# A change to a kernel

A Trainium2 kernel in raw Bass. Each change is traced through the code before it is run; then its result is given, and at the end why.

## The inputs

From the reference program:

~~~python
D_MODEL = 1024
BATCH = 1
SEQ = 512
DEPTH = 1
D_MIX = D_MODEL
D_REC = D_MIX // 2
D_ATT = D_MIX - D_REC
N_LRU_BLOCKS = 8
LRU_BLOCK = D_REC // N_LRU_BLOCKS
LRU_C = 8.0
CONV_WIDTH = 4
HEAD_DIM = 64
N_HEADS = D_ATT // HEAD_DIM
DILATED_PATTERNS = ((128, 1), (512, 4), (2048, 16))
ROPE_THETA = 10000.0
NORM_EPS = 1e-6
NEG_INF = -1e30
D_IN_PROJ = 2 * D_REC + 4 * D_ATT
SPLIT_IDX = (D_REC, 2 * D_REC, 2 * D_REC + D_ATT, 2 * D_REC + 2 * D_ATT, 2 * D_REC + 3 * D_ATT)
GRID_W = 64
CTX_LEN = 256
N_BRANCH = 3
BRANCH_WIDTH = D_MODEL // 2
POOL_WINDOWS = (2, 4, 8, 16)
POOL_GROUPS = len(POOL_WINDOWS)
POOL_GROUP_DIM = BRANCH_WIDTH // POOL_GROUPS
DIFF_HEAD_DIM = 64
DIFF_HEADS = BRANCH_WIDTH // (2 * DIFF_HEAD_DIM)
DIFF_V_DIM = 2 * DIFF_HEAD_DIM
DIFF_QK_WIDTH = DIFF_HEADS * 2 * DIFF_HEAD_DIM
DIFF_V_WIDTH = DIFF_HEADS * DIFF_V_DIM
ROPE_AXIS_FREQS = DIFF_HEAD_DIM // 4
Q_BLOCK = 128
RWKV_HEAD = 64
RWKV_HEADS = BRANCH_WIDTH // RWKV_HEAD
DECAY_LORA = 64
def setup_inputs(seed=0):
    out = dict(first_inputs(seed))
    for name, value in second_inputs(seed + 1).items():
        if name != "x":
            out[name + "_2"] = value
    return out
def setup_inputs(seed=0):
    import zlib
    import numpy as np
    out = dict(_drawn_inputs(seed))
    spreads = {}
    factors = {'conv_b': 3.531,
     'b_rg_a': 8.0,
     'b_rg_x': 8.0,
     'norm1_g_2': 4.24,
     'norm2_g_2': 3.234,
     'pool_scale_2': 3.405,
     'q_norm_g_2': 8.0,
     'k_norm_g_2': 8.0,
     'lambda_qk_2': 4.548,
     'subln_g_2': 27.596,
     'decay_w2_2': 6.55,
     'aaa_a0_2': 2.711,
     'aaa_a2_2': 3.628,
     'k_k_2': 22.417,
     'k_a_2': 3.399,
     'gn_w_2': 43.028,
     'gn_b_2': 64.0}
    for name, (base, spread) in spreads.items():
        noise = np.random.default_rng([zlib.crc32(name.encode()), seed]).standard_normal(out[name].shape)
        drawn = base * np.exp(spread * noise) if base else spread * noise
        out[name] = jnp.asarray(drawn.astype(out[name].dtype))
    for name, factor in factors.items():
        out[name] = (out[name] * factor).astype(out[name].dtype)
    return out
~~~

## The kernel

This version passes the check below. Parts that the changes do not touch are left out, as marked.

~~~python
import math
from contextlib import ExitStack
import numpy as np
import concourse.bass as bass
from concourse import mybir
F = mybir.dt.float32
I32 = mybir.dt.int32
U32 = mybir.dt.uint32
ALU = mybir.AluOpType
ACT = mybir.ActivationFunctionType
AX = mybir.AxisListType.X
D = 1024
# ... lines 13 to 60 left out
    def up(self, *name):
        self.n += 16
        self.at[name] = self.n
        return self.sem, 16
# ... lines 65 to 72 left out
    def wait_ge(self, *tokens):
        for sem, value in tokens:
            if value > self.seen.get(id(sem), 0):
                self.seen[id(sem)] = value
                self.e.wait_ge(sem, value)
# ... lines 78 to 101 left out
    def dma(self, out, in_, signal):
        self.e.dma_start(out, in_).then_inc(*signal)
# ... lines 104 to 155 left out
    def take(self, ring, *name):
        i = self.turn.get(ring, 0)
        self.turn[ring] = i + 1
        banks = ring[i % len(ring)]
        banks = banks if isinstance(banks, tuple) else (banks,)
        tokens = [t for b in banks if self.who[b] is not None for t in self.freed.get(self.who[b], ())]
        for b in banks:
            self.who[b] = name
        if len(banks) == 1:
            self.place[name] = self.tile[:, banks[0], :]
        else:
            self.place[name] = self.tile[:, banks[0]:banks[-1] + 1, :].rearrange("p a b -> p (a b)")
        return tokens
# ... lines 169 to 192 left out
            a = a.bitcast(dt)
        if dims:
            names = " ".join(dims)
            a = a.rearrange(f"p ({names}) -> p {names}", **dims)
        return a
def bc(ap, n):
    return ap.unsqueeze(2).broadcast_to([128, ap.shape[1], n])
def bm(ap, n):
    return ap.unsqueeze(1).broadcast_to([128, n, ap.shape[1]])
ALL8 = (0, 1, 2, 3, 4, 5, 6, 7)
MBANK = (7,)
GBANK = (5,)
BRBANK = (0, 1, 3, 4, 5, 7)
LBANK = (0, 1, 2, 3, 4, 5, 6)
ABANK = (0, 1, 2, 3, 4)
OBANK = (5, 6)
SPAIR = ((0, 1), (2, 3))
TPAIR = ((4, 5),)
YBANK = (6,)
XBANK = (7,)
class Stream:
    def __init__(self, bufs, counts, order):
        self.bufs, self.counts = bufs, counts
        self.slot = {c: n % len(bufs) for n, c in enumerate(order)}
        self.before = {c: order[n - len(bufs)] for n, c in enumerate(order) if n >= len(bufs)}
    def buf(self, c):
        return self.bufs[self.slot[c]]
    def count(self, c):
        return self.counts[self.slot[c]]
    def landed(self, c):
        return self.count(c)["w", c]
MAIN_CHUNKS = [0, 1, 2, 3, 6, 7, 8, 9, 10, 11, 4, 5, *range(14, 24), 12, 13, 24, 25, *range(26, 34), *range(40, 45)]
def gate_steps(order):
    busy = [i for i, s in enumerate(order) if s[0] not in ("f", "end")]
    share = [0] * len(order)
    for i in busy:
        share[i] = 2 if i < WOVEN or i > busy[-1] - 2 * WOVEN else 1
    total, out, done = sum(share), [], 0
    for i in range(len(order)):
        n = round(192 * sum(share[:i + 1]) / total)
        out.append(n - done)
        done = n
    return out
def build(nc, T_):
    def internal(name, shape, dt=F):
        return nc.dram_tensor(name, shape, dt, kind="Internal").ap()
    mods1 = internal("mods1", (3072,))
    mods2 = internal("mods2", (2, 6144))
    xd = internal("xd", (128, 4096))
    kd = [internal(f"kd{i}", (128, w)) for i, w in enumerate((2048, 3072, 3072))]
    gd = internal("gd", (24, 128, 512))
    brd = internal("brd", (2, 128, 2048))
    fd = internal("fd", (S, D))
    idxd = internal("idxd", (128 * NB, 1), I32)
    yd = internal("yd", (128 * NB, D))
    ydv = yd.rearrange("(r b) d -> r b d", b=NB)
    out_d = T_["out"].rearrange("o (t p) d -> p (o t) d", p=128)
    x_in = T_["x"].rearrange("o (t p) d -> p (o t) d", p=128)
    ctx_in = T_["ctx_2"].rearrange("o (t p) d -> p (o t) d", p=128)
    fdv = fd.rearrange("(t p) d -> p t d", p=128)
    ctx = ExitStack()
    with ctx:
        A_ = ctx.enter_context(nc.sbuf_tensor("arena", [128, NCOL], F))
        PSUM = ctx.enter_context(nc.psum_tensor("psum", [128, 8, 512], F))
        def sem(n):
            return ctx.enter_context(nc.semaphore(n))
        T, V, A, G, Y = Line(sem("s_pe"), False), Line(sem("s_dve"), True), Line(sem("s_act"), True), \
            Line(sem("s_pool"), True), Line(sem("s_sp"), False)
        ps = Psum(PSUM)
        counts = []
        def dma(name):
            counts.append(Count(sem("d_" + name)))
            return counts[-1]
        d_par, d_cst, d_x, d_bias, d_lnc, d_pos, d_wbd, d_na = [
            dma(n) for n in ("par", "cst", "x", "bias", "lnc", "pos", "wbd", "na")]
        d_mod = [dma(f"mod{i}") for i in range(3)]
        d_g1, d_n1, d_n3, d_tb, d_xd, d_br, d_rw, d_gn, d_i0, d_y0 = [
            dma(n) for n in ("g1", "n1", "n3", "tb", "xd", "br", "rw", "gn", "i0", "y0")]
        d_xb, d_re0, d_re1, d_rt, d_fd, d_sc, d_ix, d_rc = [
            dma(n) for n in ("xb", "re0", "re1", "rt", "fd", "sc", "ix", "rc")]
        d_xg, d_yo = [dma("xg0"), dma("xg1")], [dma("yo0"), dma("yo1")]
        d_xgo, d_yoo = [dma("xgo0"), dma("xgo1")], [dma("yoo0"), dma("yoo1")]
        d_sp, d_kr, d_gw = [dma(f"sp{i}") for i in range(3)], [dma("kr0"), dma("kr1")], [dma(f"gw{i}") for i in range(3)]
        d_gs, d_gl = dma("gs"), [dma(f"gl{i}") for i in range(8)]
        d_y12, d_out = [dma(f"y12_{i}") for i in range(4)], dma("out")
        ar = Arena(A_, NCOL)
        wbufs = [ar.get(4096) for _ in range(3)]
        W = Stream(wbufs, [dma(f"w{i}") for i in range(3)], MAIN_CHUNKS)
        cst, par, eps = ar.get(NCONST), ar.get(NPARAM), ar.get(4)
        cs, lamc, iov, iovn = ar.get(256, k=8, v=32), ar.get(1), ar.get(16, I32), ar.get(1, I32)
        C = {n: cst[:, a:b] for n, (a, b) in CONSTS.items()}
        P = {n: par[:, a:b] for n, (a, b) in COLS.items()}
        ident, ones = C["ident"], C["ones"]
        mark0 = ar.top
        X, HT = ar.get(4096, t=4, d=1024), ar.get(4096, k=8, s=512)
        base = ar.top
        r0 = ar.get(4096)
        sg = r0[:, 0:24]
        bias = ar.get(512)
        mrow = [ar.get(512) for _ in range(3)]
        small1, sq1 = ar.get(64), ar.get(1024)
        mods = small1[:, 40:56]
        ht1 = [r0[:, 1024 * i:1024 * (i + 1)] for i in range(4)]
        XA, XC = ar.get(2064, m=4, s=516), ar.get(2048, m=4, s=512)
        dead = Arena(A_, 0, ar.top)
        GA, QT, KT = [ar.get(2048, m=4, s=512) for _ in range(3)]
        VN, GB = [ar.get(2048, t=4, s=512) for _ in range(2)]
        tm = [ar.get(512) for _ in range(6)]
        LNC = ar.get(LNC_N)
        COS, SIN = ar.get(512), ar.get(512)
        dead.n = ar.top
        lws, nbb, st1, nst = ar.get(32), ar.get(512), ar.get(64), ar.get(64)
        posb, ang, rk, ru = tm[0].bitcast(I32), tm[1], tm[2], tm[3]
        lw = [lws[:, 4 * i:4 * i + 4] for i in range(8)]
        wbd = r0[:, 0:1024]
        sl = [r0[:, 512 * i:512 * (i + 1)] for i in range(8)]
        Sb, Pb, PTb, YB = sl[0:2], [sl[2], sl[3], tm[3]], sl[4:6], sl[6:8]
        YBT = XA.rearrange("p m s -> p (m s)")[:, 0:2048].rearrange("p (m s) -> p m s", m=4)
        G1, np_, gsc, shc, n1, gs1, sh1, sq2 = [dead.get(1024) for _ in range(8)]
        msb, ht2 = [dead.get(1024) for _ in range(2)], [dead.get(1024) for _ in range(2)]
        CX = dead.get(2048, t=2, d=1024)
        HCT = r0[:, 0:2048].rearrange("p (k s) -> p k s", k=8)
        ar.top = base + 2048
        small = ar.get(64)
        mark2 = ar.top
        TB = ar.get(NROPE)
        RP = {n: TB[:, a:b] for n, (a, b) in ROPES.items()}
        PW, lqb, SUB = ar.get(512, g=4, d=128), ar.get(256), ar.get(512)
        mark3 = ar.top
        PP = ar.get(4 * 528, m=4, s=528)
        pt = [ar.get(528) for _ in range(2)]
        B0 = ar.get(2048, m=4, s=512)
        QD, KD, VD = ar.get(2048, m=4, s=512), ar.get(3072, m=4, s=768), ar.get(3072, t=6, s=512)
        tmd = [ar.get(512) for _ in range(4)]
        B1, st2 = ar.get(2048, m=4, s=512), ar.get(64)
        Pm2 = [ar.get(768) for _ in range(2)]
        over = Arena(A_, mark3 + 4 * 528 + 2 * 528 + 2048, mark3)
        Pm = [[over.get(768) for _ in range(2)] for _ in range(2)] + [Pm2]
        AT = [over.get(768) for _ in range(2)]
        ATN = [tmd[0], tmd[1]]
        ar.top = mark2
        R, K, VR = ar.get(2048, m=4, s=512), ar.get(3072, m=4, s=768), ar.get(3072, t=6, s=512)
        WL, AL, SG, KK = ar.get(768), ar.get(768), ar.get(512), ar.get(3072, m=4, s=768)
        YS = ar.get(2048, t=4, s=512)
        W2, A2, G2 = ar.get(512), ar.get(512), ar.get(512)
        mk_top = ar.top
        MK = ar.get(NMASK)
        IRK, COEF, STG, ka1 = ar.get(32, m=4, h=8), ar.get(32, t=4, h=8), ar.get(64), ar.get(4)
        MM = {n: MK[:, a:b] for n, (a, b) in MASKS.items()}
        mark4 = ar.top
        PR, vt, kt = [ar.get(772) for _ in range(2)], [ar.get(768) for _ in range(2)], [ar.get(768) for _ in range(2)]
        m01 = ar.get(16)
        ar.top = mark4
        GW, GBi, B2 = W2.rearrange("p (m s) -> p m s", m=4), A2.rearrange("p (m s) -> p m s", m=4), R
        def place(first, w, **dims):
            for r in (*first, ar):
                if r.top + w <= r.n:
                    return r.get(w, **dims)
            raise AssertionError("no room")
        own = [[Arena(A_, 12288, 4096)], [Arena(A_, 4096, 0), Arena(A_, mark0 + 4096, mark0), Arena(A_, base + 2048, base)]]
        rflat = R.rearrange("p m s -> p (m s)")
        class Rec:
            def __init__(self, d):
                g_ = lambda w, **dims: place(own[d], w, **dims)
                later = Arena(A_, mark2 + (2048, 10240)[d] + 3072, mark2 + (2048, 10240)[d])
                self.Lr = ar.get(520, c=8, t=65)
# ... lines 359 to 386 left out
        early = A_[:, mark2 + 2048:mark2 + 4096].rearrange("p (m s) -> p m s", m=4)
        br = [early, B01[:, 1], B2]
# ... lines 389 to 433 left out
        wk = lambda c: W.buf(c).rearrange("p (k n) -> p k n", k=8)
        wq = lambda c: W.buf(c).rearrange("p (k n) -> p k n", k=4)
        q4 = lambda b: b.rearrange("p (q s) -> p q s", q=4)
        def load(c):
            if c in W.before:
                Y.wait_ge(T["w", W.before[c]])
            Y.dma(W.buf(c), T_["w"][c], W.count(c).up("w", c))
# ... lines 441 to 444 left out
        def modulation_row(j):
            T.wait_ge(V["cs"], W.landed(j), *ps.take(ALL8, "mr", j))
# ... lines 447 to 470 left out
        def pre_sync():
            Y.dma(par, T_["params"], d_par.up("par"))
            Y.dma(cst, T_["consts"], d_cst.up("cst"))
            Y.dma(bias[0:18, :], T_["bias"], d_bias.up("bias"))
            load(0)
            load(1)
            Y.dma(X, x_in, d_x.up("x"))
            load(2)
            load(3)
# ... lines 480 to 547 left out
        def proj1_sync():
            for c in (6, 7, 8, 9, 10, 11):
                load(c)
        def proj1_gpsimd():
            G.dma(LNC, T_["lnc"], d_lnc.up("lnc"))
            G.dma(posb, T_["positions"][0, :].partition_broadcast(128), d_pos.up("pos"))
        def proj1_tensor():
# ... lines 555 to 560 left out
            for c, m in PROJ1:
                T.wait_ge(W.landed(c), *ps.take(ALL8, "p1", c, m))
# ... lines 563 to 638 left out
        def ada_tensor(j, q, ring):
            c, M = ada_chunk(j), ada_m(j)
            if q < 2:
                if q == 0:
                    T.wait_ge(W.landed(c), *ps.take(ring, "ada", j))
# ... lines 644 to 671 left out
        def lru_sync():
            for j in range(4, 16):
                load(ada_chunk(j))
        def lru_gpsimd():
            G.wait_ge(T["f1", 3, 1])
            G.dma(wbd, T_["w_rg"], d_wbd.up("wbd"))
            G.dma(nbb, T_["norm_att"].partition_broadcast(128), d_na.up("na"))
# ... lines 679 to 852 left out
        def out1_sync():
            row = lambda v, i: mods2[v, i * 1024:(i + 1) * 1024].partition_broadcast(128)
            load(12)
            load(13)
# ... lines 857 to 860 left out
            Y.dma(n1, T_["norm1_g_2"].partition_broadcast(128), d_n1.up("n1"))
            Y.dma(sh1, row(0, 0), d_n3.up("sh1"))
            Y.dma(gs1, row(0, 1), d_n3.up("gs1"))
            load(24)
            load(25)
        def out1_gpsimd():
            G.wait_ge(T["pv1", 31], V["yb", 3], A["yr", 3], *mods_stored(5))
            G.dma(G1, mods1[2048:3072].partition_broadcast(128), d_g1.up("g1"))
            G.dma(np_, T_["norm_post"].partition_broadcast(128), d_g1.up("np"))
            for j in (16, 17):
                ada_gpsimd(j)
        def out1_tensor():
            T.wait_ge(V["yan"])
            for i in range(4):
                for hf in range(2):
                    T.wait_ge(W.landed(12 + hf), V["ybt", i], *ps.take(ALL8, "mix", i, hf))
# ... lines 877 to 958 left out
        def proj2_sync():
            for c in (26, 27, 28, 29):
                load(c)
        def proj2_gpsimd():
            G.wait_ge(*end1(), *mods_stored(17))
            G.dma(TB, T_["ropes"], d_tb.up("rope"))
            G.dma(PW, T_["pool_w_2"][0].rearrange("g c d -> c g d"), d_tb.up("pw"))
            G.dma(lqb, T_["lambda_qk_2"][0].rearrange("a b -> (a b)").partition_broadcast(128), d_tb.up("lq"))
            G.dma(SUB, T_["subln"].partition_broadcast(128), d_tb.up("sub"))
            G.dma(xd, X.rearrange("p t d -> p (t d)"), d_xd.up("x"))
            G.wait_ge(V["b0", 3])
            G.dma(brd[0], B0.rearrange("p m s -> p (m s)"), d_br.up("b0"))
        def proj2_tensor():
# ... lines 972 to 986 left out
            for n, m in TILES2:
                c = CHUNK2[n]
                T.wait_ge(W.landed(c), *ps.take(ALL8, "p2", n, m))
# ... lines 990 to 1034 left out
        def proj2_vector():
            def pooled(m):
# ... lines 1037 to 1052 left out
                V.ts(B0[:, m, :], ps["pw", m], P["pscale"][:, m:m + 1], None, ALU.mult).then_inc("b0", m)
# ... lines 1054 to 1091 left out
        def diff_gpsimd():
            G.wait_ge(V["b1", 3])
            G.dma(brd[1], B1.rearrange("p m s -> p (m s)"), d_br.up("b1"))
# ... lines 1095 to 1126 left out
        def diff_scalar():
            A.wait_ge(T["end2"], V["end2"], d_br["b0"])
# ... lines 1129 to 1197 left out
        def gate_load(i):
# ... lines 1199 to 1201 left out
            src = T_["w"][34 + 2 * n + m // 4, :, 1024 * (m % 4) + 512 * h_:1024 * (m % 4) + 512 * h_ + 512]
            Y.dma(GP3[i % 3].rearrange("p k n -> p (k n)"), src, d_gw[i % 3].up(i))
        def proj3_sync():
            for c in (30, 31, 32, 33):
                load(c)
# ... lines 1207 to 1209 left out
        def proj3_gpsimd():
            G.wait_ge(*end3())
            for dst, n in ((W2, "decay_w2"), (A2, "aaa_a2"), (G2, "gate_w2"), (MK, "masks")):
                G.dma(dst, T_[n], d_rw.up(n))
        def proj3_tensor():
# ... lines 1215 to 1229 left out
            for c, m, fi in TILES3:
                T.wait_ge(W.landed(c))
# ... lines 1232 to 1383 left out
        def gate_scalar(j):
            n, m = GJ[j]
            A.wait_ge(T["gw", 2 * j + 1])
            if j:
                A.wait_ge(d_gs["gs", j - 1])
# ... lines 1389 to 1397 left out
        def rec_sync():
            Y.dma(idxd.rearrange("(r b) o -> r (b o)", b=NB), T_["zeros_i"], d_i0.up("i0"))
            Y.dma(ydv[:, NP:NB, :], T_["zeros"].unsqueeze(1).broadcast_to([128, NO, D]), d_y0.up("y0"))
            for j in range(24):
# ... lines 1402 to 1405 left out
                Y.dma(gd[j], GO, d_gs.up("gs", j))
# ... lines 1407 to 1460 left out
        def rec_tensor(step, d, n, h_, fin):
# ... lines 1462 to 1579 left out
            else:
                T.mark("rend", d)
        def rec_scalar(step, d, n, h_, fin):
            B, c = recs[d], recs[d].order[n]
            if step == "p1":
                for k, (dst, b0) in enumerate(((B.sig, "w0"), (B.ag, "a0"))):
# ... lines 1586 to 1590 left out
                    for m in range(4):
                        A.act(dst[:, m, :], ps["wa", d, n, k][:, c4(m)], ACT.Sigmoid, bias=P[b0][:, 4 * d + m:4 * d + m + 1])
# ... lines 1593 to 1645 left out
            elif step == "end":
                A.mark("rend", d)
        def rec_gpsimd():
# ... lines 1649 to 1667 left out
            for dst, n in ((GW, "gn_w_2"), (GBi, "gn_b_2")):
                G.dma(dst, T_[n][0, :].partition_broadcast(128).rearrange("p (m s) -> p m s", m=4), d_gn.up(n))
            for d in range(2):
                G.mark("rend", d)
        def rec_vector(step, d, n, h_, fin):
# ... lines 1673 to 1690 left out
                    V.wait_ge(T["kn", d, n - 1, 1], T["g", d, n - 1, "k", 1])
                    if n > 1:
                        V.wait_ge(T["done", d, n - 2])
                V.tt(B.KB[:, 1], B.ag, B.ex, ALU.mult).then_inc("kb1", d, n)
                ar_ = lambda j: AR[:, :, j, :].rearrange("p m (c t) -> p m c t", c=2)
                lr = lambda o: B.Lr[:, :, o:o + 64].rearrange("p (m c) t -> p m c t", c=2)
                of = lambda a: a.rearrange("p m (c t) -> p m c t", c=2)
                if n == 1:
                    V.wait_ge(*spilled(), *first_read())
                V.tt(ar_(0), of(B.part(2, n, c)), lr(d), ALU.mult)
                if lat(d, n):
                    V.tt(ar_(1), of(B.part(0, n, c)), lr(1 - d), ALU.mult)
                V.then_inc("ar", d, n)
                V.tt(B.KB[:, 0], B.e2, B.ex, ALU.mult).then_inc("kb0", d, n)
                if lat(d, n):
                    V.tt(B.e2, B.e2, B.part(0, n, c), ALU.mult)
                V.mark("e2", d, n)
            elif step in ("g1", "g2"):
                nm, dst = (("b", GB), ("k", GK))[step == "g2"]
                w = wide3(d, n)
                if n > 1:
                    V.wait_ge(T["done", d, n - 2])
                for q in range(2):
                    V.wait_ge(T["g", d, n, nm, q])
                    V.pred(dst[:, q:8:2, 0:w], bm(MM["si%d" % d].bitcast(U32)[:, 0:w], 4), m4(ps["g", d, n, nm, q])[:, :, 0:w])
                    ps.free(V.last(), "g", d, n, nm, q)
                V.then_inc("g", d, n, nm)
                if step == "g1":
                    V.tt(TT, GB[:, :, 0:64], lm(1 - d, 0), ALU.mult)
                    V.tt(TT, TT, bm(MM["id64"], 8), ALU.add).then_inc("tt0", d, n)
                elif lat(d, n):
                    V.wait_ge(T["co", d, n])
                    if second(n):
                        V.tt(COEF[:, c - 2, :], COEF[:, c - 2, :], ps["co", d, n][:, 0:8], ALU.add)
                    else:
                        V.cp(COEF[:, c - 2, :], ps["co", d, n][:, 0:8])
                    ps.free(V.last(), "co", d, n)
            elif step[0] == "x":
                lv = int(step[1])
                V.wait_ge(T["lx", d, n, lv])
                if lv > 1 or n:
                    V.wait_ge(T["lu", d, n, lv - 1] if lv > 1 else T["lu", d, n - 1, 5])
                V.tt(B.XB, h8(ps["lx", d, n, lv]), lm(d, lv), ALU.mult).then_inc("xb", d, n, lv)
                ps.free(V.last(), "lx", d, n, lv)
            elif step[0] == "u":
                lv = int(step[1])
                b = h8(ps["lu", d, n, lv])
                V.wait_ge(T["lu", d, n, lv])
                if lv < 5:
                    o = half(B.TI, lv)[:, :, :, d, :]
                    V.tt(o, o, b[:, :, 0:32].rearrange("p h (b m) -> p h b m", m=1 << lv), ALU.add)
                o = half(TT, lv)[:, :, :, 1 - d, :]
                V.tt(o, o, b[:, :, 32:64].rearrange("p h (b m) -> p h b m", m=1 << lv), ALU.add).then_inc("tu", d, n, lv)
                ps.free(V.last(), "lu", d, n, lv)
            elif step == "a":
                if (n, h_) == (0, 0):
                    V.wait_ge(G["z", d])
                    V.zero(B.MP[0]).then_inc("mp", d, 0)
            elif step == "m":
                i = 2 * n + h_ + 1
                V.wait_ge(T["ms", d, n, h_])
                if i > 3:
                    V.wait_ge(T["done", d, i // 2 - 2])
                if i < 12:
                    V.tt(B.MP[i % 4], m4(ps["x0", d, n, h_][:, 256:512]), B.MP[(i - 1) % 4], ALU.add)
                    ps.free(V.last(), "x0", d, n, h_)
                    V.tt(B.MP[i % 4], B.MP[i % 4], bc(B.DD[n % 3][:, :, B.halves[h_]], 64), ALU.mult).then_inc("mp", d, i)
                else:
                    ps.free(T["ms", d, n, h_], "x0", d, n, h_)
            elif step == "y":
                if second(n):
                    V.wait_ge(T["y", d, n], A["y", c])
                    V.tt(YS[:, c - 2, :], YS[:, c - 2, :], ps["y", d, n], ALU.add)
                    ps.free(V.last(), "y", d, n)
                    fin[d, n] = finish_vector(d, n, c, B.q[n == 5], B.stg, T["y", d, n])
            elif step == "f":
                next(fin[d, n], None)
            elif step == "end":
                V.mark("rend", d)
        rend = lambda d: (T["rend", d], V["rend", d], A["rend", d], G["rend", d])
# ... lines 1771 to 1781 stand in the diff
            Y.dma(B01[:, 1].rearrange("p m s -> p (m s)"), brd[1], d_re1.up("b1"))
            load(42)
            for j in range(8, 24):
                Y.wait_ge(V["mg", *GJ[j - 8]])
                gate(j)
                if j == 12:
                    load(43)
# ... lines 1789 to 1795 stand in the diff
            G.dma(gs2, mods2[0, 4096:5120].partition_broadcast(128), d_rt.up("gs"))
            G.dma(sh2, mods2[0, 3072:4096].partition_broadcast(128), d_rt.up("sh"))
            G.dma(n2, T_["norm2_g_2"].partition_broadcast(128), d_rt.up("n2"))
            G.dma(WRT, T_["w_router"].rearrange("(k p) e -> p k e", p=128), d_rt.up("wr"))
            G.dma(TOK, T_["tok"], d_rt.up("tok"))
        def merge_tensor(last):
            for n, m in GJ:
                cb = 40 + n
                T.wait_ge(W.landed(cb), *ps.take(BRBANK, "br", n, m))
                if m == 0:
                    T.wait_ge(*([d_re0["b0"], d_re1["b1"]] if n < 2 else [A["b2", c] for c in (2, 3, 4, 5)]))
                for k in range(4):
                    T.mm(ps["br", n, m], wq(cb)[:, k, c4(m)], br[n][:, k, :], k == 0, k == 3)
                T.then_inc("br", n, m)
                for g in last:
                    next(g, None)
                if m == 7:
                    T.mark("w", cb)
                if (n, m) == (1, 7):
                    T.mark("br0")
        def merge_scalar(last):
            A.wait_ge(*rend(0), *rend(1))
            for j, (n, m) in enumerate(GJ):
                A.wait_ge(d_gl[j % 8][j])
                A.act(gt[j % 8], gt[j % 8], ACT.Sigmoid).then_inc("sgt", n, m)
                for g in last:
                    next(g, None)
                if (n, m) == (1, 7):
                    A.mark("br0")
        def merge_vector(last):
            V.wait_ge(*rend(0), *rend(1))
            for j, (n, m) in enumerate(GJ):
                if (n, m) == (2, 0):
                    V.mark("br0")
                    V.wait_ge(T["br0"], A["br0"])
                    V.zero(onesr, value=1.0)
                    V.zero(GP, value=-3.0e38)
                    V.zero(SUM[:, 0, :])
                    V.zero(LE, value=-3.0e38)
                    V.wait_ge(d_rt["tok"])
                    V.stt(gs2, gs2, 1.0, n2, ALU.add, ALU.mult)
                gg = gt[j % 8]
                V.wait_ge(A["sgt", n, m], T["br", n, m])
                if n == 0:
                    V.tt(MG[:, m, :], gg, ps["br", n, m], ALU.mult)
                    ps.free(V.last(), "br", n, m)
                else:
                    V.tt(gg, gg, ps["br", n, m], ALU.mult)
                    ps.free(V.last(), "br", n, m)
                    V.tt(MG[:, m, :], MG[:, m, :], gg, ALU.add)
                V.then_inc("mg", n, m)
                for g in last:
                    next(g, None)
        def route_gpsimd():
            G.wait_ge(V["di"], d_i0["i0"], d_rt["tok"])
            for i in range(4):
                for j in range(2):
                    G.scatter(idxd, DI[:, i, j:j + 1], TOK[:, i:i + 1], d_sc.up(i, j))
            G.wait_ge(d_sc[3, 1])
            G.dma(IDX, idxd.rearrange("(r b) o -> r (b o)", b=NB), d_ix.up("ix"))
        def route_tensor():
            T.wait_ge(V["mg", 2, 7])
            for i in range(5):
                if i < 4:
                    for hf in range(2):
                        T.wait_ge(W.landed(43 + hf), *ps.take(ALL8, "ow", i, hf))
                        for k in range(8):
                            T.mm(ps["ow", i, hf], MG[:, k, c4(i)], wk(43 + hf)[:, k, :], k == 0, k == 7)
                        T.then_inc("ow", i, hf)
                        if i == 3:
                            T.mark("w", 43 + hf)
                if i:
                    T.wait_ge(V["h3", i - 1])
                    turn8("f4", i - 1, ht3[i - 1], ALL8)
                    T.wait_ge(A["f4", i - 1, 0], V["f4", i - 1, 1], d_rt["wr"], *ps.take(ALL8, "rt", i - 1))
                    for k in range(8):
                        T.mm(ps["rt", i - 1][:, 0:36], HT[:, k, c4(i - 1)], WRT[:, k, :], k == 0, k == 7)
                    T.then_inc("rt", i - 1)
            T.wait_ge(V["in"], *ps.take(ALL8, "rank"))
            b, flat = ps["rank"], lambda a: a.rearrange("p t e -> p (t e)")
            T.mm(b[:, 0:128], C["tri"], flat(IN), True, False)
            T.mm(b[:, 0:128], ones, flat(SUM[:, 0:4, :]), False, True)
            T.mm(b[:, 128:160], ones, SUM[:, 4, :], True, True).then_inc("rank")
            T.mark("end5")
        def route_scalar():
            ss = small
            for i in range(5):
                if i < 4:
                    A.wait_ge(V["x2", i])
                    A.act(sq3, X[:, i, :], ACT.Square, accum_out=ss[:, i:i + 1])
                    A.act(ss[:, 8 + i:9 + i], ss[:, i:i + 1], ACT.Sqrt, bias=eps[:, 0:1], scale=1.0 / D).then_inc("ss", i)
                    A.wait_ge(V["h3", i])
# ... lines 1888 to 1987 left out
        def experts_sync():
            free = [T["w", MAIN_CHUNKS[-3]], T["w", 41], T["w", MAIN_CHUNKS[-2]], T["w", MAIN_CHUNKS[-1]],
                    T["rt", 3], T["rt", 3], T["ow", 3, 1], T["rt", 3]]
            for n, (p, q) in enumerate(used(NP)):
                Y.wait_ge(free[n] if n < 8 else T["we", WE.before[p, q]])
                chunk = 45 + 3 * (p + NP * (q % 2)) + q // 2
                Y.dma(WE.buf((p, q)), T_["w"][chunk], WE.count((p, q)).up("w", (p, q)))
# ... lines 1995 to 2001 left out
        def expert_enter_tensor(T, V, ps, p, j, W_):
            w = [W_.buf((p, 2 * j + s)).rearrange("p (k n) -> p k n", k=8) for s in range(2)]
            T.wait_ge(W_.landed((p, 2 * j)), W_.landed((p, 2 * j + 1)), V["xt", p, 1], *ps.take(ALL8, "en", p, j))
# ... lines 2005 to 2016 left out
        def expert_leave_tensor(T, A, ps, p, W_):
            w = [W_.buf((p, 4 + s)).rearrange("p (k n) -> p k n", k=4) for s in range(2)]
            T.wait_ge(W_.landed((p, 4)), W_.landed((p, 5)), A["act", p])
# ... lines 2020 to 2086 left out
        def over_load(r, p, q):
            if (p, q) in WO.before:
                Y.wait_ge(oT["we", WO.before[p, q]])
            src = T_["w"][0] if Y.dry else T_["w"][bass.ds(r * 3 + (45 + q // 2), 1)][0]
            Y.dma(WO.buf((p, q)), src, WO.count((p, q)).up("w", (p, q)))
# ... lines 2092 to 2134 left out
        def tail_vector():
            tV.wait_ge(d_rc["rowC"])
            for i in range(4):
                b0, b1 = y12[i]
                tV.wait_ge(tA["y", i], d_y12[i][1])
                tV.stt(b0, b1, Gg[:, i, 1:2], b0, ALU.mult, ALU.add)
                tV.tt(b0, b0, rowC, ALU.mult).then_inc("y", i)
                if i % 2:
                    tV.tt(X[:, i, :], X[:, i, :], b0, ALU.add).then_inc("x3", i)
# ... lines 2144 to 2362 left out
def mask_constants():
# ... lines 2364 to 2366 left out
    for d in range(2):
# ... lines 2368 to 2374 left out
        before = (t < s) if d == 0 else (t > s)
        c["si%d" % d] = np.concatenate([before, before | (t == s)], 1)
# ... lines 2377 to 2428 left out
~~~

## The check

Each version is built for the chip and then run in the instruction-level simulator with its race detector on. The run must end, and the outputs must be finite and agree with the reference within bounds. A version can fail by a data race, a semaphore race, a deadlock, NaN or inf, wrong values, a read of memory that it has not written, or a refusal by the build. The simulator fills memory that was never written with NaN and refuses most reads of bytes that still belong to an earlier tile. The race detector takes semaphore waits and drains, with what follows from them, as order. Queue order serves between TensorE's matmuls and transposes, except in the row-tile case below; on another engine it does not order a compute instruction's write after an earlier compute instruction's read, whatever the distance. It also counts as data races, when nothing orders them, two engines on one PSUM bank and 32-partition quadrant, reads included; two matmuls from different row tiles of one tiling mode into one bank and quadrant; and two Pool instructions in which different Q7 cores both read or both write the same 16 partitions, the cores being counted from each operand's start partition. A wait on an engine's compute instruction covers its earlier compute instructions. Most reads of SBUF or PSUM bytes last written under another tensor's name are refused, padding included.

## Change 1, to the kernel above

~~~diff
--- before.py
+++ after.py
@@ -1771,11 +1771,7 @@
         def merge_sync():
             def gate(j):
                 Y.dma(gt[j % 8], gd[j], d_gl[j % 8].up(j))
-            Y.wait_ge(*rend(0))
-            Y.dma(early.rearrange("p m s -> p (m s)"), brd[0], d_re0.up("b0"))
-            load(40)
-            load(41)
-            Y.wait_ge(d_gs["gs", 23])
+            Y.wait_ge(*rend(0), d_gs["gs", 23])
             for j in range(8):
                 gate(j)
             Y.wait_ge(*rend(1))
@@ -1789,7 +1785,12 @@
                 if j == 20:
                     load(44)
         def merge_gpsimd():
-            G.wait_ge(*rend(0), *rend(1))
+            G.wait_ge(*rend(0))
+            G.dma(early.rearrange("p m s -> p (m s)"), brd[0], d_re0.up("b0"))
+            for c in (40, 41):
+                G.wait_ge(T["w", W.before[c]])
+                G.dma(W.buf(c), T_["w"][c], W.count(c).up("w", c))
+            G.wait_ge(*rend(1))
             G.dma(X.rearrange("p t d -> p (t d)"), xd, d_xb.up("x"))
             G.wait_ge(T["br0"], V["br0"], A["br0"])
             G.dma(rowA, mods2[0, 2048:3072].partition_broadcast(128), d_rt.up("rowA"))
~~~

### Trace

1. Hunks in order.
   - Hunk 1, `merge_sync`: removes the `d_re0` "b0" read of `brd[0]` into `early`, and `load(40)` and `load(41)`. The waits on `rend(0)` and `d_gs["gs", 23]` are joined.
   - Hunk 2, `merge_gpsimd`: issues the same three transfers from G, each chunk after `T["w", W.before[c]]`, with `W.count(c).up("w", c)`. The wait on `rend(1)` now comes after them.

2. Slots of the stream. `MAIN_CHUNKS` by position: 0,1,2,3 at 0-3; 6..11 at 4-9; 4,5 at 10-11; 14..23 at 12-21; 12,13 at 22-23; 24,25 at 24-25; 26..33 at 26-33; 40..44 at 34-38. With three buffers, 40 is slot 34%3=1, 41 is slot 2, 42 is slot 0, 43 is slot 1, 44 is slot 2. `before`: 40→31, 41→32, 42→33, 43→40, 44→41.

3. Is each buffer free when G writes it? `G.wait_ge(T["w", W.before[c]])` waits for 31 and then 32, the same tokens that `load` used on Y. The tensor marks for 31 and 32 come after its waits on their landing, so the older loads' increments are also behind G. With `G.wait_ge(*rend(0))` ahead of them, for the scratch that `own[0]` places in slots 1 and 2, the buffer overwrite is ordered.

4. Is the `early` transfer ordered? G writes brd[0] in `proj2_gpsimd` and reads it back here. The Trainium skill's DMA page says queue placement does not order a dependent DMA; a completion wait is needed. `diff_scalar` has `A.wait_ge(T["end2"], V["end2"], d_br["b0"])`, and `rend(0)` contains `A["rend", 0]`, a later mark on A. G waits on `rend(0)` before the read, so the dependency is carried. The destination was guarded by `rend(0)` before, and still is. Its consumer waits on `d_re0["b0"]`, whose only printed increment is this one.

5. Is the operand legal on G? The copies are fp32 to fp32, DRAM to SBUF, with no cast and no transpose. The software path takes them.

6. Do the gate transfers lose an order? Y still waits `rend(0)` and `d_gs["gs", 23]` before `gate(0)`. Removed transfers carried no completion wait, so none vanished for `gt`. Y lost the waits on `T["w", 31]` and `T["w", 32]`, but `load(42)` still waits `T["w", 33]`, a later tensor mark that covers both.

7. Does the late `rend(1)` wait expose anything? `X` is still loaded after it. The W buffers need their tensor marks and `rend(0)`, and `early` only `rend(0)`. G's own marks stand at the end of `rec_gpsimd`, for work that it issued earlier, so G cannot deadlock on itself.

8. Now the semaphore values. `up` does `self.n += 16; self.at[name] = self.n`: the value belonging to a chunk is set by the order in which the Python calls `up`, not by the order on the chip. Earlier every printed `up` on a W count came through `load` on Y, so call order and issue order agreed. Now slot 1 receives 40 from `merge_gpsimd` and 43 from `merge_sync`; slot 2 receives 41 from `merge_gpsimd` and 44 from `merge_sync`. Is the call order still 40 before 43?

9. The code that calls the bodies is in left-out lines. Most printed phases that have both define `_sync` first and `_gpsimd` next, then tensor, scalar and vector. Tokens such as `T["w", 40]` are used by Y ahead of the tensor code, and `Y.dry` shows a preliminary pass that collects them. If the sync body is traced first, phase by phase or whole engine by whole engine, `merge_sync` calls `up` for 43 and 44 before `merge_gpsimd` calls it for 40 and 41. A dry pass repeats the same numbering and does not mend it.

10. Numbers under that order. Let slot 1's count be N after chunk 31. 43 gets N+16 and 40 gets N+32. On the chip G issues 40 first and the semaphore reaches N+16. The tensor's first merge trip (n,m)=(0,0) executes `T.wait_ge(W.landed(40), ...)`, which asks for N+32.

11. Who supplies the other 16? Only 43, issued by Y at j == 12 in `merge_sync`. `load(43)` first does `Y.wait_ge(T["w", 40])`, and that mark follows (0,7) on the tensor queue. Y is stopped even sooner: j=8 waits `V["mg", *GJ[0]]`, which needs `T["br", 0, 0]`. Thus T waits for 43, 43 waits for T, and the vector and scalar lines drain behind them. Slot 2 has the same shape with 41 at its second value and 44 at its first.

12. Could another increment rescue the wait? A later expert load on the same counter, if one shares it, is behind Y's blocked queue. G's next step waits `T["br0"]`, which lies after T's first merge trip. No printed increment can reach N+32.

13. With the opposite call order (gpsimd body first) the values are 40 at N+16 and 43 at N+32. Are increments from two issuers then ordered? 43 is issued only after `T["w", 40]`, itself after `landed(40)`, so two in-flight transfers never share the count. That case has no fault in the printed lines.

14. Weighing. Memory order, legality and buffer reuse all close. The one weak place is numbering by trace order for counts now raised from two engine bodies. The printed arrangement favours sync before gpsimd, which gives a certain cycle between the tensor wait for chunk 40 and Y's load of chunk 43. The driver lines that would settle it are left out, so a pass stays possible. In a pass, the riskiest access would be G's write of chunk 40, closed by `G.wait_ge(*rend(0))` and `G.wait_ge(T["w", W.before[c]])`. The forecast is a deadlock at the first merge matmul.

Verdict before the run: it deadlocks (chance of passing: 36 in 100).

### Result

The version deadlocked.

~~~text
DeadlockException: Deadlock detected!
simulate(): machine quiescent with 37 timeline(s) still parked — deadlock:
  Core 0: PE waits for PL, PL waits for PE.
  The program has branches, so an instruction said to be still to come may never run.
  Core 0: PE is stuck at I-63 (Matmult, kernel.py:147): d_w1 (Sem165) is 16 and must be >= 32. PL I-15081 (DMACopy, kernel.py:103) would add 16, but comes 94 instructions after I-14937, where PL is stuck; 11 more instructions would add to it.
  Core 0: PL is stuck at I-14937 (DMACopy, kernel.py:103): s_pe (Sem100) is 1 and must be >= 13. PE I-70 (Matmult, kernel.py:147) would add 1, 
~~~

## Trying a fix

PE needs `d_w1` at 32 and finds 16, at I-63 near its start. `load(1)` is the first transfer into slot 1, so `W.landed(1)` should be 16; slot 1's other early value is missing. PL is stuck at I-14937, needing `s_pe` at 13 with 1 reached, while PL I-15081, likely chunk 40's copy, would add the 16. The change's `up("w", c)` in `merge_gpsimd` is therefore traced before the sync bodies: 40 takes 16 and chunk 1 takes 32. This is the call-order dependence of step 8, in the direction opposite to step 10. Chunk 41 shifts slot 2 alike. A repair must number 40 and 41 after 31 and 32 and before 43 and 44. Calling `up` in `merge_sync` supplies that; G only needs to raise the semaphore.

~~~diff
--- before.py
+++ after.py
@@ -1773,4 +1773,6 @@
                 Y.dma(gt[j % 8], gd[j], d_gl[j % 8].up(j))
             Y.wait_ge(*rend(0), d_gs["gs", 23])
+            for c in (40, 41):
+                W.count(c).up("w", c)
             for j in range(8):
                 gate(j)
@@ -1790,5 +1792,5 @@
             for c in (40, 41):
                 G.wait_ge(T["w", W.before[c]])
-                G.dma(W.buf(c), T_["w"][c], W.count(c).up("w", c))
+                G.dma(W.buf(c), T_["w"][c], (W.count(c).sem, 16))
             G.wait_ge(*rend(1))
             G.dma(X.rearrange("p t d -> p (t d)"), xd, d_xb.up("x"))
~~~

All `up` calls for the two slots are again in sync order, so chunk 1 gets 16 and 40 and 41 regain their old values. G raises the same semaphores by 16, after `T["w", 31]` and `T["w", 32]`; 43 and 44 are issued only after the tensor marks for 40 and 41. The remaining risks are an unseen user of these counts and a race hidden by the early stop. Neither shows in the printed lines, so a pass is likely. Chance of passing: 88 in 100.

The patched version stopped with an error in the simulator.

~~~text
RuntimeError: Attempt to update semaphore #165 d_w1 in software dma but it must start at 0 and instead its value is 176
~~~

### A second try, on top of the first

The first try's numbering cause stands: PE now gets past chunk 1. Its patch fell short, for a second fault shows that the early stop had hidden. A software DMA, which one from G is, may use a semaphore only if it starts at 0, and `d_w1` is 176. Slot 1 receives positions 1, 4, ..., 31 of `MAIN_CHUNKS` from Y before chunk 40 at position 34: eleven loads, and 11 * 16 = 176. Chunk 41 would meet the same on slot 2. The Trainium skill's DMA page asks for a dedicated semaphore that is 0 at first use. Chunks 40 and 41 each need one, so that neither completion fills the other's count, and `merge_tensor`, their printed consumer, must wait on those. Their reservations on the slot counts then go. `d_re0` already serves only its own transfer.

~~~diff
--- before.py
+++ after.py
@@ -276,4 +276,5 @@
         d_gs, d_gl = dma("gs"), [dma(f"gl{i}") for i in range(8)]
         d_y12, d_out = [dma(f"y12_{i}") for i in range(4)], dma("out")
+        d_wg = [dma("wg0"), dma("wg1")]
         ar = Arena(A_, NCOL)
         wbufs = [ar.get(4096) for _ in range(3)]
@@ -1773,6 +1774,4 @@
                 Y.dma(gt[j % 8], gd[j], d_gl[j % 8].up(j))
             Y.wait_ge(*rend(0), d_gs["gs", 23])
-            for c in (40, 41):
-                W.count(c).up("w", c)
             for j in range(8):
                 gate(j)
@@ -1792,5 +1791,5 @@
             for c in (40, 41):
                 G.wait_ge(T["w", W.before[c]])
-                G.dma(W.buf(c), T_["w"][c], (W.count(c).sem, 16))
+                G.dma(W.buf(c), T_["w"][c], d_wg[c - 40].up("w", c))
             G.wait_ge(*rend(1))
             G.dma(X.rearrange("p t d -> p (t d)"), xd, d_xb.up("x"))
@@ -1805,5 +1804,5 @@
             for n, m in GJ:
                 cb = 40 + n
-                T.wait_ge(W.landed(cb), *ps.take(BRBANK, "br", n, m))
+                T.wait_ge(W.landed(cb) if n == 2 else d_wg[n]["w", cb], *ps.take(BRBANK, "br", n, m))
                 if m == 0:
                     T.wait_ge(*([d_re0["b0"], d_re1["b1"]] if n < 2 else [A["b2", c] for c in (2, 3, 4, 5)]))
~~~

`d_wg` is raised only by G, once each from 0, and PE waits for 16 on each. The slot counts are raised in the main stream by Y alone, so their numbering follows sync order. Buffer reuse still rests on `rend(0)`, `T["w", 31]`, `T["w", 32]`, `T["w", 40]` and `T["w", 41]`. The new risks are two more semaphores against the chip's limit and a left-out line that asks `W.landed` for 40 or 41. Both look small. Chance of passing: 88 in 100.

The patched version passed the check.

The run confirms that each slot's numbering is Y's again and that a semaphore starting at 0 serves each G load; no chip ran it. The patch cures both faults and gives up only the shared slot counts. "A repair must number 40 and 41 after 31 and 32" is false: the passing patch takes them off those counts. The first try's "G only needs to raise the semaphore" is false too: the simulator refused exactly that. "each need one" is too strong: one dedicated semaphore with a wait for 32 would do.

## Why change 1 failed

The first fault's rule comes from `up` and the first message: a target follows the order in which Python calls `up`, across all engine bodies. Before the change every printed `up` on a slot count came through `load` on Y, so call order and issue order agreed. A chip would hang too, since the wait value can never be met.

The second fault's rule comes from the simulator's refusal and the Trainium skill's DMA page: a DMA issued from G takes a dedicated semaphore that is 0 at its first use. Correct numbering cannot meet it on a count that Y has already raised. Before the change the printed transfers on the slot counts were all issued by Y, and G's printed transfers had counts that Y does not raise.

The trace in hindsight. The outcome was reached through the right mechanism in the wrong direction. Step 8, numbering by call order, decided it.

Step 9 took as its case, on left-out lines, "the sync body is traced first", and step 14's "favours sync before gpsimd" bet on it wrongly. Step 10's "43 gets N+16 and 40 gets N+32" follows from that case but did not happen. Step 13 took the opposite order only phase by phase, so its "no fault in the printed lines" is false when Pool's whole program is traced first. It is false even with the numbers in order, as the first try's run shows: the shared semaphore itself was refused. Step 5's "The software path takes them" looked at dtype, memory and transpose, not at the semaphore that the transfer raises. Step 14's "deadlock at the first merge matmul" is false: PE stopped near its start, in a cycle with Pool and not with Y's load of chunk 43. Its "The one weak place is numbering by trace order" is false as well: the semaphore itself was a second one. Step 12's "G's next step waits `T["br0"]`" skips `G.wait_ge(*rend(1))`.

The patched version passed, which supports the closings on buffer reuse and the `early` read.

To carry over. When a transfer moves to another engine's body but keeps a counter whose targets are assigned as Python calls `up`, recompute every target on that counter, from its first use, for each possible order of calling the bodies, including one engine's whole program before another's. When it moves to the Pool queue, also check that its semaphore is dedicated and still 0 at the first use there.
